# A change to a kernel

A Trainium2 kernel in Tile for eight cores. Each change is traced through the code before it is run; then its result is given, and at the end why.

## The inputs

From the reference program:

~~~python
D_MODEL = 1024
BATCH = 1
SEQ = 512
DEPTH = 2
GRID_W = 64
CTX_LEN = 256
CHUNK = 128
A_GROUPS = 4
A_W = D_MODEL // 2
A_GROUP_DIM = A_W // A_GROUPS
B_HEAD_DIM = 64
B_W = D_MODEL // 2
B_HEADS = B_W // B_HEAD_DIM
WIN_H = 8
WIN_W = 16
MIX_IN = 2 * A_W + 3 * B_W
MIX_OUT = A_W + B_W
CONV_K = 31
CONV_W = D_MODEL
FFN = 4 * D_MODEL
N_EVEN = (DEPTH + 1) // 2
N_ODD = DEPTH // 2
EPS = 1e-6
NEG = -1e30
kernel_name = "hybrid_gmlp_natten_conformer_dit"
_drawn_inputs = setup_float32
def setup_float32(seed: int = 0) -> dict:
    key = jax.random.key(0)
    ks = jax.random.split(key, 24)
    f32 = jnp.float32
    nrm = lambda k, shape, s: jax.random.normal(k, shape, f32) * s
    D = D_MODEL
    return {
        "x": nrm(ks[0], (BATCH, SEQ, D), 1.0),
        "c": nrm(ks[1], (BATCH, D), 1.0),
        "ctx": nrm(ks[2], (BATCH, CTX_LEN, D), 1.0),
        "c_ctx": nrm(ks[3], (D,), 1.0),
        "w_mod": nrm(ks[4], (DEPTH, D, 6 * D), 0.5 * D ** -0.5),
        "b_mod": nrm(ks[5], (DEPTH, 6 * D), 0.02),
        "norm_g": 1.0 + nrm(ks[6], (DEPTH, 2, D), 0.05),
        "w_in": nrm(ks[7], (N_EVEN, D, MIX_IN), D ** -0.5),
        "w_out": nrm(ks[8], (N_EVEN, MIX_OUT, D), MIX_OUT ** -0.5),
        "ln_v_g": 1.0 + nrm(ks[9], (N_EVEN, A_W), 0.05),
        "w_sp": nrm(ks[10], (N_EVEN, A_GROUPS, CHUNK, CHUNK), CHUNK ** -0.5),
        "b_sp": 1.0 + nrm(ks[11], (N_EVEN, A_GROUPS, CHUNK), 0.1),
        "rpb": nrm(ks[12], (N_EVEN, B_HEADS, 2 * WIN_H - 1, 2 * WIN_W - 1), 0.1),
        "w_pw1": nrm(ks[13], (N_ODD, D, 2 * CONV_W), D ** -0.5),
        "b_pw1": nrm(ks[14], (N_ODD, 2 * CONV_W), 0.02),
        "w_dw": nrm(ks[15], (N_ODD, CONV_K, CONV_W), CONV_K ** -0.5),
        "b_dw": nrm(ks[16], (N_ODD, CONV_W), 0.02),
        "ln_c_g": 1.0 + nrm(ks[17], (N_ODD, CONV_W), 0.05),
        "ln_c_b": nrm(ks[18], (N_ODD, CONV_W), 0.02),
        "w_pw2": nrm(ks[19], (N_ODD, CONV_W, D), CONV_W ** -0.5),
        "b_pw2": nrm(ks[20], (N_ODD, D), 0.02),
        "w_ff1": nrm(ks[21], (DEPTH, D, FFN), D ** -0.5),
        "w_ff2": nrm(ks[22], (DEPTH, FFN, D), FFN ** -0.5),
        "final_g": 1.0 + nrm(ks[23], (D,), 0.05),
    }
def setup_float32(seed=0):
    import zlib
    import numpy as np
    out = dict(_drawn_inputs(seed))
    spreads = {}
    factors = {'ctx': 129.424,
     'ln_v_g': 7.194,
     'b_sp': 3.472,
     'rpb': 52.464,
     'b_pw1': 8.0,
     'b_dw': 8.0,
     'ln_c_g': 6.062,
     'ln_c_b': 28.23,
     'b_pw2': 8.0,
     'c_ctx': 8.0}
    for name, (base, spread) in spreads.items():
        noise = np.random.default_rng([zlib.crc32(name.encode()), seed]).standard_normal(out[name].shape)
        drawn = base * np.exp(spread * noise) if base else spread * noise
        out[name] = __import__('jax').numpy.asarray(drawn.astype(out[name].dtype))
    for name, factor in factors.items():
        out[name] = (out[name] * factor).astype(out[name].dtype)
    return out
def setup_inputs():
    return {k: jnp.asarray(v).astype(jnp.bfloat16) for k, v in setup_float32(0).items()}
~~~

## The kernel

This version passes the check below. Parts that the changes do not touch are left out, as marked.

~~~python
import numpy as np
import ml_dtypes
import concourse.tile as tile
from concourse import bass, mybir
F32 = mybir.dt.float32
BF = mybir.dt.bfloat16
ACT = mybir.ActivationFunctionType
OP = mybir.AluOpType
AX = mybir.AxisListType
ALL = ("core_a", "core_b", "hbm")
PAIR = ("core_a", "core_b")
EPS = 1e-6
# ... lines 13 to 30 left out
    bf = ml_dtypes.bfloat16
    ident = np.eye(128)
    oh = np.zeros((128, 64))
# ... lines 34 to 37 left out
    sel = np.zeros((128, 256))
# ... lines 39 to 53 left out
def kernel(tc: tile.TileContext, ins: dict, outs: list) -> None:
    nc = tc.nc
    out = outs[0]
    consts_d = nc.inline_tensor(_constants(), name="own_consts")
    from contextlib import ExitStack
    with ExitStack() as es:
# ... lines 60 to 66 left out
        LNEXP, TANH, GELU = "natural_log_exp_and_others", "exp_and_others", "gelu_apprx_tanh_and_others"
        def table(name):
            act.preload_act_table_set(name)
        def T(shape, dt, name, tag=None):
            return wp.tile(shape, dt, name=name, tag=tag or name, bufs=1)
        def R(shape, dt, name, bufs):
            return wp.tile(shape, dt, name=name, tag=name, bufs=bufs)
        def acc(name):
            return ps.tile([128, 512], F32, name=name, tag="acc", bufs=4)
        def sml(name):
            return ps.tile([128, 512], F32, name=name, tag="sml", bufs=2)
        def tps(name, dt=F32):
            return ps.tile([128, 512 if dt == F32 else 1024], dt, name=name, tag="tps", bufs=2)
        def gate(load, after):
            tc.add_manual_dep(
                load.ins, after.ins.name,
                mybir.DependencyInfo(mybir.DependencyClass.Sync, mybir.DependencyReason.DATA),
                reason="load window",
            )
        r_e0 = T([128, 8, 32], F32, "r_e0")
        r_e1 = T([128, 8, 32], F32, "r_e1")
        r_e2 = T([128, 8, 48], F32, "r_e2")
        r_hx = [T([128, 4, 8, 64], BF, f"r_hx{i}") for i in range(2)]
        r_hc = T([128, 8, 8, 32], BF, "r_hc")
        r_mix = [T([128, 8, 32], BF, f"r_mix{i}") for i in range(2)]
# ... lines 92 to 94 left out
        r_cv = [T([128, 8, 32], BF, f"r_cv{i}") for i in range(2)]
        r_fin = [r_x[i][:].rearrange("p r k t -> p r (k t)") for i in range(2)]
        shared = [r_e0, r_e1, r_e2, r_hc, *r_hx, *r_mix, *r_x, *r_r, *r_rs, *r_cv]
        cst = T([128, 1216], BF, "cst")
        cT = T([128, 2], BF, "cT")
        xrow = T([96, 1024], BF, "xrow")
        stA = T([128, 128], BF, "stA")
        stB = T([66, 128], BF, "stB")
        wm = [T([128, 6144], BF, f"wm{l}") for l in range(2)]
        wi = T([128, 8, 6, 64], BF, "wi")
        rpb = T([15, 31], BF, "rpb")
        wsp = T([128, 128], BF, "wsp")
        bsp = T([64, 128], BF, "bsp")
        lnv = T([64, 1], BF, "lnv")
        wo = T([128, 8, 1024], BF, "wo", "wo")
# ... lines 110 to 120 stand in the diff
        sync.dma_start(out=wm[0][:, 1024:2048], in_=ins["w_mod"][0, :, 1024:2048])
# ... lines 122 to 132 stand in the diff
        pool.dma_start(out=lnv[:], in_=ins["ln_v_g"][0].unsqueeze(1))
        ident = cst[:, 0:128]
        oh = cst[:, 128:192]
        sel = cst[:, 192:448]
        mask = cst[:, 448:1216].rearrange("p (v b r c) -> p v b r c", v=3, b=2, r=8)
        onesm = T([128, 128], BF, "onesm")
# ... lines 139 to 144 stand in the diff
        vt = T([128, 9, 128], BF, "vt")
        ypad = T([128, 542], BF, "ypad")
        dve.memset(qT[0:64, :, :, :], 0.0)
        dve.memset(kT[0:64, :, :], 0.0)
        dve.memset(kcT[0:64, :], 0.0)
        dve.memset(vt[:, :, 0:64], 0.0)
        dve.memset(ypad[:, 0:15], 0.0)
        dve.memset(ypad[:, 527:542], 0.0)
# ... lines 153 to 158 left out
        def exchange(dst, src, pattern, kind):
            sem = next(sems)
            inc = cc.remote_dma_broadcast_einops(dst, src, remote_sem=sem, **{kind: pattern})
            cc.wait_inc(sem, inc, acquire=[dst])
        def gather(dst, src):
            n = len(src.shape) - 1
            f = " ".join("abc"[:n])
            exchange(dst, src, f"R p {f} -> S p R {f}", "repeat")
        def scatter(dst, src):
            n = len(src.shape) - 2
            f = " ".join("abc"[:n])
            exchange(dst, src, f"R p S {f} -> S p R {f}", "rearrange")
        def rsqrt(dst, src, tmp):
            act.activation(tmp, src, ACT.Ln, bias=epsb[0 : tmp.shape[0], :])
            act.activation(dst, tmp, ACT.Exp, scale=-0.5)
        def bc_t(v, n=32):
            return v.unsqueeze(1).to_broadcast([128, 8, n])
        def bc_f(v, n=32):
            return v.unsqueeze(2).to_broadcast([128, 8, n])
        ce = T([128, 2], F32, "ce")
        act.activation(ce[:], cT[:], ACT.Exp, scale=-1.0)
        dve.tensor_scalar(ce[:], ce[:], 1.0, None, OP.add)
        cr = T([128, 2], F32, "cr")
# ... lines 182 to 204 stand in the diff
            pe.transpose(xTv[:, k, :], xn[:, k * 128 : (k + 1) * 128], ident[0:96, 0:96])
        vA_t = tps("vA_t", BF)
# ... lines 207 to 212 stand in the diff
            return mv[:, l * 48 + s * 8 : l * 48 + s * 8 + 8]
        def gain(name, scale, l, s):
            a = T([128, 8], F32, name)
# ... lines 216 to 221 stand in the diff
        dve.tensor_tensor(mv[:, 0:16], m0v[:, :, 0], vA[:, 0:16], OP.add)
# ... lines 223 to 231 stand in the diff
        dve.tensor_tensor(mc[:], m0v[:, :, 1], vA[:, 0:16], OP.add)
# ... lines 233 to 263 stand in the diff
            p = sml("bias_ps")
# ... lines 265 to 272 stand in the diff
            dve.tensor_tensor(
# ... lines 274 to 296 stand in the diff
        f1s = [ins["w_ff1"][l].rearrange("(k p) n -> p k n", p=128) for l in range(2)]
        f2s = [ins["w_ff2"][l].rearrange("(k p) n -> p k n", p=128) for l in range(2)]
        for q in range(2):
            for h in range(2):
                src = ins["w_out"][0, h * 512 + q * 256 : h * 512 + (q + 1) * 256, :].rearrange("(r p) f -> p r f", p=64)
                sync.dma_start(out=wo[h * 64 : (h + 1) * 64, 4 * q : 4 * q + 4, :], in_=src)
        for q in range(2):
            sync.dma_start(out=wf1[0][:, 4 * q : 4 * q + 4, :], in_=f1s[0][:, 4 * q : 4 * q + 4, :])
        uT = T([64, 512], BF, "uT")
        gg = T([128, 4, 128], F32, "gg")
        act.activation(uT[:], uq_ps[0:64, :], ACT.Gelu_apprx_tanh)
# ... lines 308 to 319 stand in the diff
                    g_ps[:, n * 128 : n * 128 + 128], r_hx[k // 4][:, k % 4, 2 * n : 2 * n + 2, :].rearrange("p a b -> p (a b)"),
# ... lines 321 to 331 stand in the diff
            vk4[:, :, 8:56].rearrange("p r (b c) -> p b r c", c=16),
# ... lines 333 to 339 stand in the diff
            s_ps.append(s)
            qb = qT[:, b, :, :].rearrange("p r c -> p (r c)")
            pe.matmul(s[:, 0:256], ident, bias[:, (0, 1, 1, 2)[b], :], start=True, stop=False, skip_group_check=True)
            for blk in range(2):
                pe.matmul(
                    s[:, blk * 128 : blk * 128 + 128], qb,
                    kT[:, :, kcs + 16 * blk : kcs + 16 * blk + 16], start=False, stop=(blk == 1),
# ... lines 347 to 353 stand in the diff
            rs = R([128, 1], F32, "rsum", 4)
# ... lines 355 to 369 stand in the diff
        def values(b):
            kcs = (0, 8, 24, 32)[b]
            vs = [starts.index(kcs), starts.index(kcs + 16), 7, 8]
# ... lines 373 to 381 stand in the diff
        v_ps = tps("v_ps", BF)
        vv = v_ps[:, 0:576].rearrange("p (j c) -> p j c", j=9)
# ... lines 384 to 414 stand in the diff
            bsp[:].unsqueeze(1).to_broadcast([64, 4, 128]), OP.mult, OP.add,
        )
        sgr = sg[:].rearrange("p n (a c) -> p (n a) c", c=64)
# ... lines 418 to 437 stand in the diff
            p = sml("fold_ps")
            for m in range(nm):
                for k in range(8):
                    pe.matmul(
                        p[:, m : m + 1], w[:, k, m * 128 : m * 128 + 128], sh[:, k : k + 1],
                        start=(k == 0), stop=(k == 7),
                    )
# ... lines 445 to 451 stand in the diff
            return b
        bf = [None, None]
        def project(w, src, name):
            ps2 = [tps(f"{name}a"), tps(f"{name}b")]
            for f in range(8):
                for k in range(8):
                    pe.matmul(
# ... lines 459 to 469 stand in the diff
            rt = R([128, 32], F32, "rt", 2)
# ... lines 471 to 492 stand in the diff
                rv = r_r[i][:].rearrange("p r t -> p (r t)")
                for m in range(4):
                    p = acc("ff1_ps")
                    for k in range(8):
                        mm = pe.matmul(
                            p[:, 0:256], wf1[l][:, k, m * 128 : m * 128 + 128], r_x[i][:, :, k, :],
                            start=(k == 0), stop=(k == 7),
                        )
                        if first is None:
                            first = mm
                            loads(first)
                    t = R([128, 256], F32, "ft", 2)
                    dve.tensor_tensor(t[:], p[:, 0:256], rv, OP.mult)
# ... lines 506 to 512 stand in the diff
                p = acc("ff2_ps")
                for m in range(4):
                    pe.matmul(
                        p[:, 0:256], wf2[l][:, m, f * 128 : f * 128 + 128], hid[i][:, m, :],
                        start=(m == 0), stop=(m == 3),
                    )
                pv = p[:, 0:256].rearrange("p (r t) -> p r t", t=32)
                if f % 2:
                    dve.tensor_scalar(snd[i][:, :, f, :], pv, g[:, f : f + 1], None, OP.mult)
                else:
                    act.activation(snd[i][:, :, f, :], pv, ACT.Copy, scale=g[:, f : f + 1])
            def summed(i):
                p = tps("rs_ps")
                for r in range(8):
                    pe.matmul(
                        p[:, 0:256], ident, r_rs[i][:, r].rearrange("p f t -> p (f t)"), start=(r == 0), stop=(r == 7)
                    )
# ... lines 530 to 602 stand in the diff
            for s in (1, 0):
                p = acc("pw1_ps")
# ... lines 605 to 641 stand in the diff
            for k in range(8):
                pe.matmul(st[:, 32:64], onesm[:], csq[:, k, :], start=(k == 0), stop=(k == 7))
            cm = R([128, 64], F32, "cm", 2)
# ... lines 645 to 706 stand in the diff
                pe.transpose(fo_ps[32 * g : 32 * g + 32, (k % 2) * 128 : (k % 2) * 128 + 128], yf[:, k, :], ident)
# ... lines 708 to 714 stand in the diff
~~~

## The check

Each version is built for the chip and then run in the instruction-level simulator with its race detector on. The run must end, and the outputs must be finite and agree with the reference within bounds. A version can fail by a data race, a semaphore race, a deadlock, NaN or inf, wrong values, a read of memory that it has not written, or a refusal by the build. The simulator fills memory that was never written with NaN and refuses most reads of bytes that still belong to an earlier tile. Tile gives a tile its slot at its first write; tiles of one tag take their slots in the order in which the code first writes them, while other ready work may be reordered; a deadlock over slots is found when the kernel is built. The race detector takes semaphore waits and drains, with what follows from them, as order. Queue order serves between TensorE's matmuls and transposes, except in the row-tile case below; on another engine it does not order a compute instruction's write after an earlier compute instruction's read, whatever the distance. It also counts as data races, when nothing orders them, two engines on one PSUM bank and 32-partition quadrant, reads included; two matmuls from different row tiles of one tiling mode into one bank and quadrant; and two Pool instructions in which different Q7 cores both read or both write the same 16 partitions, the cores being counted from each operand's start partition. A wait on an engine's compute instruction covers its earlier compute instructions. Most reads of SBUF or PSUM bytes last written under another tensor's name are refused, padding included.

## Change 1, to the kernel above

~~~diff
--- before.py
+++ after.py
@@ -110,11 +110,10 @@
         wf1 = [T([128, 8, 512], BF, "wf1_0"), None]
         wf2 = [T([128, 4, 1024], BF, "wf2_0"), None]
         wp1 = T([128, 8, 2, 128], BF, "wp1")
-        table(LNEXP)
         pid = sync.partition_id()
         pidx = pid + 1 - 2 * (pid % 2)
         sync.dma_start(out=cT[:, 0:1], in_=ins["c"][0].unsqueeze(1))
-        act.dma_start(out=cT[:, 1:2], in_=ins["c_ctx"][:].unsqueeze(1))
+        sync.dma_start(out=cT[:, 1:2], in_=ins["c_ctx"][:].unsqueeze(1))
         act.dma_start(out=xrow[0:64, :], in_=ins["x"][0])
         act.dma_start(out=xrow[64:96, :], in_=ins["ctx"][0])
         sync.dma_start(out=wm[0][:, 0:1024], in_=ins["w_mod"][0, :, 0:1024])
@@ -122,11 +121,23 @@
         act.dma_start(out=cst[:, 0:128], in_=consts_d[:, 0:128])
         sync.dma_start(out=stA[0:96, :], in_=ins["b_mod"][:, :].rearrange("l (t f) -> (l t) f", f=128))
         sync.dma_start(out=stA[96:128, :], in_=ins["norm_g"][:, :, :].rearrange("l s (t f) -> (l s t) f", f=128))
-        act.dma_start(out=cst[:, 128:1216], in_=consts_d[:, 128:1216])
+        act.dma_start(out=cst[:, 128:448], in_=consts_d[:, 128:448])
+        act.dma_start(out=cst[:, 448:1216], in_=consts_d[:, 448:1216])
+        table(LNEXP)
         win = ins["w_in"][0].rearrange("(k p) n -> p k n", p=128)
         for s, base in enumerate((0, 1024, 2048, 1536, 512)):
             sync.dma_start(out=wi[:, :, s, :], in_=win[:, :, bass.ds(pid * 64 + base, 64)])
         sync.dma_start(out=wi[:, :, 5, :], in_=win[:, :, bass.ds(pidx * 64 + 512, 64)])
+        v8 = lambda ap: ap.rearrange("o (t f) -> (o t) f", f=128)
+        sync.dma_start(out=stB[0:8, :], in_=ins["final_g"][:].rearrange("(t f) -> t f", f=128))
+        sync.dma_start(out=stB[8:16, :], in_=v8(ins["ln_c_g"][:, :]))
+        sync.dma_start(out=stB[16:24, :], in_=v8(ins["ln_c_b"][:, :]))
+        sync.dma_start(out=stB[24:32, :], in_=v8(ins["b_pw2"][:, :]))
+        sync.dma_start(out=stB[32:63, :], in_=ins["w_dw"][0])
+        sync.dma_start(out=stB[63:64, :], in_=ins["b_dw"][:, :])
+        sync.dma_start(
+            out=stB[64:66, :], in_=ins["b_pw1"][0].rearrange("(s f) -> s f", s=2)[:, bass.ds(pid * 128, 128)]
+        )
         pool.dma_start(out=rpb[:], in_=ins["rpb"][0, 0])
         pool.dma_start(out=wsp[:], in_=ins["w_sp"][0, 0])
         pool.dma_start(out=bsp[:], in_=ins["b_sp"][0, 0:1, :].broadcast_to([64, 128]))
@@ -139,6 +150,8 @@
         dve.memset(onesm[:], 1.0 / 1024)
         epsb = T([128, 1], F32, "epsb")
         dve.memset(epsb[:], EPS)
+        tb = T([128, 15, 48], BF, "tb")
+        dve.memset(tb[:], 0.0)
         qT = T([128, 4, 8, 16], BF, "qT")
         kT = T([128, 8, 64], BF, "kT")
         kcT = T([128, 256], BF, "kcT")
@@ -182,23 +195,29 @@
         dve.reciprocal(cr[:], ce[:])
         sc = T([128, 2], BF, "sc")
         dve.tensor_tensor(sc[:], cr[:], cT[:], OP.mult)
-        def mod_partial(l, t0, n, dst, cols):
-            p = acc("mod_ps")
-            pv = p[:, 0 : 2 * n].rearrange("p (n c) -> p n c", c=2)
+        def mod_mm(l, t0, n, p):
+            cols = 1 if t0 or l else 2
             for j in range(n):
                 t = t0 + j
-                pe.matmul(pv[:, j, :], wm[l][:, t * 128 : (t + 1) * 128], sc[:], start=True, stop=True)
-            dve.tensor_copy(dst, pv[:, :, 0:cols])
+                pe.matmul(
+                    p[:, cols * j : cols * j + cols], wm[l][:, t * 128 : (t + 1) * 128], sc[:, 0:cols], start=True, stop=True
+                )
         e0 = T([128, 16, 2], F32, "e0")
-        mod_partial(0, 0, 16, e0[:], 2)
+        e0_ps = acc("mod_ps")
+        mod_mm(0, 0, 16, e0_ps)
+        dve.tensor_copy(e0[:], e0_ps[:, 0:32].rearrange("p (n c) -> p n c", c=2))
         gather(r_e0[:], e0[:].rearrange("p n c -> p (n c)"))
         xsq = T([96, 1024], BF, "xsq", "rl0")
         ssq = T([96, 1], F32, "ssq")
         act.activation(xsq[:], xrow[:], ACT.Square, scale=1.0 / 32, accum_out=ssq[:])
         srs = T([96, 1], F32, "srs")
         rsqrt(srs[:], ssq[:], ssq[:])
+        rp_ps = tps("rp_ps", BF)
+        pe.transpose(rp_ps[0:31, 0:15], rpb[:], ident[0:15, 0:15])
         xn = T([96, 1024], BF, "xn")
         dve.tensor_scalar(xn[:], xrow[:], srs[:], None, OP.mult)
+        rpbT = T([31, 15], BF, "rpbT")
+        dve.tensor_copy(rpbT[:], rp_ps[0:31, 0:15])
         xT_ps = tps("xT_ps", BF)
         xTv = xT_ps[:, 0:768].rearrange("p (k t) -> p k t", k=8)
         for k in range(8):
@@ -207,6 +226,16 @@
         pe.transpose(vA_t[:, 0:128], stA[:], ident)
         vA = T([128, 128], F32, "vA")
         dve.tensor_copy(vA[:], vA_t[:, 0:128])
+        for j in range(2):
+            p = sml("tb_ps")
+            for i in range(24):
+                o = 24 * j + i
+                pe.matmul(p[0:16, i * 15 : i * 15 + 15], oh[0:31, 47 - o : 63 - o], rpbT[:], start=True, stop=True)
+            act.copy(tb[0:16, :, j * 24 : j * 24 + 24], p[0:16, 0:360].rearrange("p (c d) -> p d c", d=15))
+        x0_ps = tps("x0_ps", BF)
+        x0v = x0_ps[:, 0:512].rearrange("p (k t) -> p k t", k=8)
+        for k in range(8):
+            pe.transpose(x0v[:, k, :], xrow[0:64, k * 128 : (k + 1) * 128], ident[0:64, 0:64])
         mv = T([128, 96], F32, "mv")
         mc = T([128, 16], F32, "mc")
         def vec(l, s):
@@ -216,6 +245,11 @@
             o = 96 + l * 16 + s * 8
             dve.scalar_tensor_tensor(a[:], scale, 1.0, vA[:, o : o + 8], OP.add, OP.mult)
             return a
+        def affine(k, dst, src, scale, shift):
+            if k % 3 == 2:
+                act.activation(dst, src, ACT.Identity, bias=shift[:, k : k + 1], scale=scale[:, k : k + 1])
+            else:
+                dve.tensor_scalar(dst, src, scale[:, k : k + 1], shift[:, k : k + 1], OP.mult, OP.add)
         m0 = T([128, 32], F32, "m0")
         dve.tensor_reduce(m0[:], r_e0[:].rearrange("p r f -> p f r"), AX.X, OP.add)
         m0v = m0[:].rearrange("p (n c) -> p n c", c=2)
@@ -223,9 +257,7 @@
         ax = gain("ax", vec(0, 1), 0, 0)
         hx = T([128, 8, 64], BF, "hx")
         for k in range(8):
-            dve.tensor_scalar(
-                hx[:, k, :], xTv[:, k, 0:64], ax[:, k : k + 1], mv[:, k : k + 1], OP.mult, OP.add
-            )
+            affine(k, hx[:, k, :], xTv[:, k, 0:64], ax, mv)
             if k == 3:
                 exchange(r_hx[0][:], hx[:, 0:4, :], "R p k t -> S p k R t", "repeat")
         exchange(r_hx[1][:], hx[:, 4:8, :], "R p k t -> S p k R t", "repeat")
@@ -233,31 +265,12 @@
         ac = gain("ac", mc[:, 8:16], 0, 0)
         hc = T([128, 8, 32], BF, "hc")
         for k in range(8):
-            dve.tensor_scalar(
-                hc[:, k, :], xTv[:, k, 64:96], ac[:, k : k + 1], mc[:, k : k + 1], OP.mult, OP.add
-            )
+            affine(k, hc[:, k, :], xTv[:, k, 64:96], ac, mc)
         gather(r_hc[:], hc[:])
         table(GELU)
-        x0_ps = tps("x0_ps", BF)
-        x0v = x0_ps[:, 0:512].rearrange("p (k t) -> p k t", k=8)
-        for k in range(8):
-            pe.transpose(x0v[:, k, :], xrow[0:64, k * 128 : (k + 1) * 128], ident[0:64, 0:64])
         x0 = [T([128, 8, 32], F32, f"x0{i}", f"xA{i}") for i in range(2)]
         for i in range(2):
-            dve.tensor_copy(x0[i][:], x0v[:, :, 32 * i : 32 * i + 32])
-        rp_ps = tps("rp_ps", BF)
-        pe.transpose(rp_ps[0:31, 0:15], rpb[:], ident[0:15, 0:15])
-        rpbT = T([31, 15], BF, "rpbT")
-        dve.tensor_copy(rpbT[:], rp_ps[0:31, 0:15])
-        tb = T([16, 15, 48], BF, "tb")
-        for j in range(2):
-            p = sml("tb_ps")
-            for i in range(24):
-                o = 24 * j + i
-                pe.matmul(p[0:16, i * 15 : i * 15 + 15], oh[0:31, 47 - o : 63 - o], rpbT[:], start=True, stop=True)
-            dve.tensor_copy(
-                tb[:, :, j * 24 : j * 24 + 24], p[0:16, 0:360].rearrange("p (c d) -> p d c", d=15)
-            )
+            act.copy(x0[i][:], x0v[:, :, 32 * i : 32 * i + 32])
         bias = T([128, 3, 256], BF, "bias")
         def bias_table(v):
             o = (16, 8, 0)[v]
@@ -265,8 +278,7 @@
             for blk in range(2):
                 for qr in range(8):
                     pe.matmul(
-                        p[:, blk * 128 : blk * 128 + 128],
-                        sel[0:16, 112 - 16 * qr : 240 - 16 * qr],
+                        p[:, blk * 128 : blk * 128 + 128], sel[:, 112 - 16 * qr : 240 - 16 * qr],
                         tb[:, 7 - qr : 15 - qr, o + 16 * blk : o + 16 * blk + 16],
                         start=(qr == 0), stop=(qr == 7),
                     )
@@ -274,23 +286,34 @@
                 bias[:, v, :], p[:, 0:256], mask[:, v].rearrange("p b r c -> p (b r c)"), OP.add
             )
         bias_table(0)
+        bias_table(1)
+        vB = T([128, 66], F32, "vB")
+        vB_ps = tps("vB_ps", BF)
+        pe.transpose(vB_ps[:, 0:66], stB[:], ident[0:66, 0:66])
+        dve.tensor_copy(vB[:], vB_ps[:, 0:66])
+        wdh = T([128, 31], F32, "wdh")
+        dve.tensor_scalar(wdh[:], vB[:, 32:63], 0.5, None, OP.mult)
+        diag = T([128, 31, 128], BF, "diag")
+        def taps(a, b):
+            for j in range(a, b):
+                pool.tensor_scalar(diag[:, j, :], ident, wdh[:, j : j + 1], None, OP.mult)
+        taps(0, 12)
         wspT_ps = tps("wspT_ps", BF)
         pe.transpose(wspT_ps[:, 0:128], wsp[:], ident)
         wspT = T([128, 128], BF, "wspT")
         dve.tensor_copy(wspT[:], wspT_ps[:, 0:128])
-        bias_table(1)
         uq_ps, vk_ps, g_ps, kc_ps = acc("uq_ps"), acc("vk_ps"), acc("g_ps"), acc("kc_ps")
-        for kh in range(2):
-            for dst, s in ((uq_ps, 0), (vk_ps, 2)):
-                for k in range(4 * kh, 4 * kh + 4):
-                    m = pe.matmul(
-                        dst[:], wi[:, k, s : s + 2, :].rearrange("p a b -> p (a b)"), r_hx[kh][:, k - 4 * kh, :, :],
-                        start=(k == 0), stop=(k == 7),
-                    )
-                    if k == 0 and s == 0:
-                        first_in = m
-            if kh == 0:
-                bias_table(2)
+        def proj_in(dst, s, kh):
+            for k in range(4 * kh, 4 * kh + 4):
+                m = pe.matmul(
+                    dst[:], wi[:, k, s : s + 2, :].rearrange("p a b -> p (a b)"), r_hx[kh][:, k - 4 * kh, :, :],
+                    start=(k == 0), stop=(k == 7),
+                )
+            return m
+        first_in = proj_in(uq_ps, 0, 0)
+        proj_in(vk_ps, 2, 0)
+        bias_table(2)
+        proj_in(uq_ps, 0, 1)
         ld = sync.dma_start(out=wm[0][:, 2048:4096], in_=ins["w_mod"][0, :, 2048:4096])
         gate(ld, first_in)
         sync.dma_start(out=wm[0][:, 4096:6144], in_=ins["w_mod"][0, :, 4096:6144])
@@ -308,12 +331,6 @@
         dve.tensor_scalar(
             qT[64:128, :, :, :], uq_ps[64:128, :].rearrange("p (r b c) -> p b r c", r=8, b=4), 0.125, None, OP.mult
         )
-        dve.tensor_copy(kT[64:128, :, :].rearrange("p a b -> p (a b)"), vk_ps[64:128, :])
-        for k in range(8):
-            pe.matmul(
-                kc_ps[:, 0:256], wi[:, k, 2:4, :].rearrange("p a b -> p (a b)"), r_hc[:, :, k, :],
-                start=(k == 0), stop=(k == 7),
-            )
         for n in range(4):
             for k in range(8):
                 pe.matmul(
@@ -321,11 +338,32 @@
                     wi[:, k, 4:6, :].rearrange("p a b -> p (a b)"), start=(k == 0), stop=(k == 7),
                 )
         act.activation(gg[:].rearrange("p a b -> p (a b)"), g_ps[:], ACT.Gelu_apprx_tanh)
+        proj_in(vk_ps, 2, 1)
+        gst = T([128, 4, 6], F32, "gst")
+        gmv = T([128, 4, 2], F32, "gmv")
+        gr = T([128, 4], F32, "gr")
+        gn = T([128, 4, 128], BF, "gn")
+        for n in range(4):
+            dve.bn_stats(gst[:, n, :], gg[:, n, :])
+        for n in range(4):
+            dve.bn_aggr(gmv[:, n, :], gst[:, n, :])
+        for k in range(8):
+            pe.matmul(
+                kc_ps[:, 0:256], wi[:, k, 2:4, :].rearrange("p a b -> p (a b)"), r_hc[:, :, k, :],
+                start=(k == 0), stop=(k == 7),
+            )
+        act.copy(kT[64:128, :, :].rearrange("p a b -> p (a b)"), vk_ps[64:128, :])
         table(LNEXP)
+        dve.tensor_copy(kcT[64:128, :], kc_ps[64:128, 0:256])
         starts = [0, 16, 32, 48, 8, 24, 40]
         vf = T([64, 9, 128], BF, "vf")
         vk4 = vk_ps[0:64, :].rearrange("p (r c) -> p r c", c=64)
-        dve.tensor_copy(kcT[64:128, :], kc_ps[64:128, 0:256])
+        grt = T([128, 4], F32, "grt")
+        rsqrt(gr[:], gmv[:, :, 1], grt[:])
+        for n in range(4):
+            pool.tensor_scalar(
+                gn[:, n, :], gg[:, n, :], gmv[:, n, 0:1], gr[:, n : n + 1], OP.subtract, OP.mult
+            )
         act.copy(vf[:, 0:4, :].rearrange("p b (r c) -> p b r c", c=16), vk4.rearrange("p r (b c) -> p b r c", c=16))
         dve.tensor_copy(
             vf[:, 4:7, :].rearrange("p b (r c) -> p b r c", c=16),
@@ -333,7 +371,7 @@
         )
         act.copy(vf[:, 7:9, :], kc_ps[0:64, 0:256].rearrange("p (j t) -> p j t", j=2))
         mixT = [T([128, 8, 32], BF, f"mixT{i}") for i in range(2)]
-        s_ps, pt, rsum, pn, pTs = [], [], [], [], []
+        s_ps, pt, rsum, pn, pTs, os_ = [], [], [], [], [], []
         def scores(b):
             kcs = (0, 8, 24, 32)[b]
             s = acc("s_ps")
@@ -347,7 +385,7 @@
                     skip_group_check=True,
                 )
             pe.matmul(s[:, 256:512], qb, kcT[:], start=True, stop=True, skip_group_check=True)
-        def softmax_a(b):
+        def top(b):
             nm = R([128, 1], F32, "nm", 4)
             dve.tensor_reduce(nm[:], s_ps[b][:], AX.X, OP.max, negate=True)
             p = R([128, 512], BF, "pt", 3)
@@ -355,15 +393,17 @@
             act.activation(p[:], s_ps[b][:], ACT.Exp, bias=nm[:], accum_out=rs[:])
             pt.append(p)
             rsum.append(rs)
-        def softmax_b(b):
+        def normed(b):
             ri = R([128, 1], F32, "rinv", 4)
             dve.reciprocal(ri[:], rsum[b][:])
             q = R([128, 512], BF, "pn", 2)
             dve.tensor_scalar(q[:], pt[b][:], ri[:], None, OP.mult)
+            pn.append(q)
+        def flip(b):
             t = tps("pT_ps", BF)
             tv = t[:, 0:512].rearrange("p (j t) -> p j t", j=4)
             for j in range(4):
-                pe.transpose(tv[:, j, :], q[:, j * 128 : j * 128 + 128], ident)
+                pe.transpose(tv[:, j, :], pn[b][:, j * 128 : j * 128 + 128], ident)
             pT = R([128, 4, 128], BF, "pT", 2)
             act.copy(pT[:], tv)
             pTs.append(pT)
@@ -373,9 +413,11 @@
             o = sml("o_ps")
             for j in range(4):
                 pe.matmul(o[:, 0:128], vt[:, vs[j], :], pTs[b][:, j, :], start=(j == 0), stop=(j == 3))
+            os_.append(o)
+        def mixed(b):
             dve.tensor_copy(
                 mixT[b // 2][64:128, :, 16 * (b % 2) : 16 * (b % 2) + 16],
-                o[64:128, 0:128].rearrange("p (r c) -> p r c", c=16),
+                os_[b][64:128, 0:128].rearrange("p (r c) -> p r c", c=16),
             )
         for b in range(3):
             scores(b)
@@ -384,31 +426,30 @@
         for j in range(9):
             pe.transpose(vv[:, j, :], vf[:, j, :], ident[0:64, 0:64])
         scores(3)
-        softmax_a(0)
-        softmax_a(1)
+        top(0)
+        top(1)
+        e1 = T([128, 32, 1], F32, "e1")
+        e1_ps = sml("e1_ps")
+        mod_mm(0, 16, 32, e1_ps)
+        normed(0)
+        flip(0)
+        top(2)
         dve.tensor_copy(vt[:, :, 64:128], vv)
-        softmax_b(0)
-        gst = T([128, 4, 6], F32, "gst")
-        gmv = T([128, 4, 2], F32, "gmv")
-        gr = T([128, 4], F32, "gr")
-        gn = T([128, 4, 128], BF, "gn")
-        for n in range(4):
-            dve.bn_stats(gst[:, n, :], gg[:, n, :])
-        for n in range(4):
-            dve.bn_aggr(gmv[:, n, :], gst[:, n, :])
-        grt = T([128, 4], F32, "grt")
-        rsqrt(gr[:], gmv[:, :, 1], grt[:])
+        normed(1)
+        flip(1)
+        dve.tensor_copy(e1[:], e1_ps[:, 0:32].unsqueeze(2))
+        gather(r_e1[:], e1[:].rearrange("p a b -> p (a b)"))
+        top(3)
         values(0)
-        softmax_a(2)
-        softmax_b(1)
-        values(1)
-        for n in range(4):
-            pool.tensor_scalar(
-                gn[:, n, :], gg[:, n, :], gmv[:, n, 0:1], gr[:, n : n + 1], OP.subtract, OP.mult
-            )
+        normed(2)
+        mixed(0)
         sp_ps = sml("sp_ps")
         for n in range(4):
             pe.matmul(sp_ps[:, n * 128 : n * 128 + 128], gn[:, n, :], wspT[:], start=True, stop=True)
+        flip(2)
+        values(1)
+        normed(3)
+        mixed(1)
         sg = T([64, 4, 128], BF, "sg")
         dve.scalar_tensor_tensor(
             sg[:], sp_ps[0:64, :].rearrange("p (n q) -> p n q", q=128), lnv[:],
@@ -418,20 +459,17 @@
         ur = uT[:].rearrange("p (r c) -> p r c", c=64)
         dve.tensor_tensor(mixT[0][0:64, :, :], sgr[:, :, 0:32], ur[:, :, 0:32], OP.mult)
         scatter(r_mix[0][:], mixT[0][:])
-        softmax_a(3)
-        softmax_b(2)
-        e1 = T([128, 32, 1], F32, "e1")
-        mod_partial(0, 16, 32, e1[:], 1)
-        gather(r_e1[:], e1[:].rearrange("p a b -> p (a b)"))
         dve.tensor_tensor(mixT[1][0:64, :, :], sgr[:, :, 32:64], ur[:, :, 32:64], OP.mult)
+        flip(3)
         values(2)
-        softmax_b(3)
+        mixed(2)
         values(3)
+        mixed(3)
         scatter(r_mix[1][:], mixT[1][:])
         m1 = T([128, 32], F32, "m1")
         dve.tensor_reduce(m1[:], r_e1[:].rearrange("p r f -> p f r"), AX.X, OP.add)
         dve.tensor_tensor(mv[:, 16:48], m1[:], vA[:, 16:48], OP.add)
-        def fold_in(l, s, g, w, nm, name, half=None):
+        def fold_in(l, s, g, w, nm, name, on_act):
             a = gain(f"a{name}", vec(l, s + 1), l, g)
             sh = T([128, 8], BF, f"sh{name}")
             dve.tensor_copy(sh[:], vec(l, s))
@@ -445,7 +483,7 @@
             b = T([128, nm], F32, f"b{name}")
             dve.tensor_copy(b[:], p[:, 0:nm])
             for k in range(8):
-                if k % 4 == 3:
+                if k < on_act:
                     act.activation(w[:, k, :], w[:, k, :], ACT.Copy, scale=a[:, k : k + 1])
                 else:
                     dve.tensor_scalar(w[:, k, :], w[:, k, :], a[:, k : k + 1], None, OP.mult)
@@ -459,11 +497,13 @@
                         ps2[f // 4][:, (f % 4) * 32 : (f % 4) * 32 + 32], w[:, k, f * 128 : f * 128 + 128],
                         src[:, k, :], start=(k == 0), stop=(k == 7),
                     )
-            return [ps2[f // 4][:, (f % 4) * 32 : (f % 4) * 32 + 32] for f in range(8)]
-        def send_tokens(i, x, pay):
+            return ps2
+        def send_tokens(i, pay):
             gather(r_x[i][:], pay[:])
             sq = R([128, 8, 32], BF, "sq", 2)
             act.activation(sq[:], pay[:], ACT.Square)
+            return sq
+        def send_scales(i, sq):
             p = sml("st_ps")
             for k in range(8):
                 pe.matmul(p[:, 0:32], onesm[:], sq[:, k, :], start=(k == 0), stop=(k == 7))
@@ -471,22 +511,30 @@
             rr = R([128, 32], F32, "rr", 2)
             rsqrt(rr[:], p[:, 0:32], rt[:])
             gather(r_r[i][:], rr[:])
+        def gated_residual(i, banks, g, x, xo):
+            pay = R([128, 8, 32], BF, "pay", 2)
+            tmp = R([128, 8, 32], F32, "tmp", 2)
+            for h in range(2):
+                s = slice(4 * h, 4 * h + 4)
+                dve.tensor_tensor(
+                    tmp[:, s, :], banks[h][:, 0:128].rearrange("p (f t) -> p f t", t=32),
+                    g[:, s].unsqueeze(2).to_broadcast([128, 4, 32]), OP.mult,
+                )
+                dve.tensor_tensor(pay[:, s, :], tmp[:, s, :], x[:, s, :], OP.add)
+            sq = send_tokens(i, pay)
+            pool.tensor_tensor(xo[:], tmp[:], x[:], OP.add)
+            return sq
         x1 = [T([128, 8, 32], F32, f"x1{i}", f"xB{i}") for i in range(2)]
         x2 = [T([128, 8, 32], F32, f"x2{i}", f"xA{i}") for i in range(2)]
         xb = [T([128, 8, 32], F32, f"xb{i}", f"xB{i}") for i in range(2)]
         x3 = [T([128, 8, 32], F32, f"x3{i}", f"xA{i}") for i in range(2)]
-        def out_proj(i):
-            y = project(wo, r_mix[i], "y_ps")
-            pay = R([128, 8, 32], BF, "pay", 2)
-            for f in range(8):
-                dve.scalar_tensor_tensor(pay[:, f, :], y[f], vec(0, 2)[:, f : f + 1], x0[i][:, f, :], OP.mult, OP.add)
-            send_tokens(i, None, pay)
-            for f in range(8):
-                dve.scalar_tensor_tensor(x1[i][:, f, :], y[f], vec(0, 2)[:, f : f + 1], x0[i][:, f, :], OP.mult, OP.add)
-        out_proj(0)
-        bf[0] = fold_in(0, 3, 1, wf1[0], 4, "f0")
-        out_proj(1)
-        def ffn(l, x, filler, loads):
+        bf[0] = fold_in(0, 3, 1, wf1[0], 4, "f0", 5)
+        sq0 = gated_residual(0, project(wo, r_mix[0], "y_ps"), vec(0, 2), x0[0], x1[0])
+        y1 = project(wo, r_mix[1], "y_ps")
+        send_scales(0, sq0)
+        sq1 = gated_residual(1, y1, vec(0, 2), x0[1], x1[1])
+        taps(12, 20)
+        def ffn(l, loads, pre, mid, after0, after1):
             hid = [T([128, 4, 256], BF, f"hid{l}{i}", f"hid{i}") for i in range(2)]
             first = None
             for i in range(2):
@@ -506,7 +554,7 @@
                     rl = R([128, 256], BF, "rl", 2)
                     act.activation(rl[:], t[:], ACT.Relu, bias=bf[l][:, m : m + 1])
                     dve.tensor_tensor(hid[i][:, m, :], rl[:], rl[:], OP.mult)
-                    filler(4 * i + m)
+                    pre(4 * i + m)
             g = vec(l, 5)
             snd = [T([128, 8, 8, 32], BF, f"snd{l}{i}", f"snd{i}") for i in range(2)]
             def ff2(i, f):
@@ -530,73 +578,71 @@
                 return p[:, 0:256].rearrange("p (f t) -> p f t", t=32)
             for f in range(8):
                 ff2(0, f)
+                if f == 3:
+                    mid()
             scatter(r_rs[0][:], snd[0][:])
-            for f in range(8):
+            for f in range(6):
                 ff2(1, f)
+            p = summed(0)
+            ff2(1, 6)
+            st = after0(p)
+            ff2(1, 7)
             scatter(r_rs[1][:], snd[1][:])
-            return summed
-        v8 = lambda ap: ap.rearrange("o (t f) -> (o t) f", f=128)
-        vB = T([128, 66], F32, "vB")
+            return after1(st, summed)
         gB = T([128, 8], F32, "gB")
         gH = T([128, 8], F32, "gH")
-        wdh = T([128, 31], F32, "wdh")
         bgt = T([128, 1], F32, "bgt")
         bat = T([128, 1], F32, "bat")
-        diag = T([128, 31, 128], BF, "diag")
         e2 = T([128, 48, 1], F32, "e2")
-        bp = []
+        wp2 = T([128, 8, 1024], BF, "wp2", "wo")
+        p2 = ins["w_pw2"][0].rearrange("(k p) n -> p k n", p=128)
+        def load_p2(q):
+            return sync.dma_start(out=wp2[:, 2 * q : 2 * q + 2, :], in_=p2[:, 2 * q : 2 * q + 2, :])
         def loads0(first):
             ld = sync.dma_start(out=wf2[0][:], in_=f2s[0])
             gate(ld, first)
-            sync.dma_start(out=stB[0:8, :], in_=ins["final_g"][:].rearrange("(t f) -> t f", f=128))
-            sync.dma_start(out=stB[8:16, :], in_=v8(ins["ln_c_g"][:, :]))
-            sync.dma_start(out=stB[16:24, :], in_=v8(ins["ln_c_b"][:, :]))
-            sync.dma_start(out=stB[24:32, :], in_=v8(ins["b_pw2"][:, :]))
-            sync.dma_start(out=stB[32:63, :], in_=ins["w_dw"][0])
-            sync.dma_start(out=stB[63:64, :], in_=ins["b_dw"][:, :])
-            sync.dma_start(
-                out=stB[64:66, :], in_=ins["b_pw1"][0].rearrange("(s f) -> s f", s=2)[:, bass.ds(pid * 128, 128)]
-            )
             sync.dma_start(out=wm[1][:, 0:3072], in_=ins["w_mod"][1, :, 0:3072])
             sync.dma_start(out=wm[1][:, 3072:6144], in_=ins["w_mod"][1, :, 3072:6144])
             p1 = ins["w_pw1"][0].rearrange("(k p) (s n) -> p k s n", p=128, s=2)
-            for s in range(2):
-                sync.dma_start(out=wp1[:, :, s, :], in_=p1[:, :, s, bass.ds(pid * 128, 128)])
-        def filler0(j):
-            if j == 3:
-                vB_ps = tps("vB_ps", BF)
-                pe.transpose(vB_ps[:, 0:66], stB[:], ident[0:66, 0:66])
-                dve.tensor_copy(vB[:], vB_ps[:, 0:66])
-                dve.tensor_scalar(wdh[:], vB[:, 32:63], 0.5, None, OP.mult)
-            if j >= 4:
-                for t in range(8 * (j - 4), min(8 * (j - 4) + 8, 31)):
-                    dve.tensor_scalar(diag[:, t, :], ident, wdh[:, t : t + 1], None, OP.mult)
-        summed = ffn(0, x1, filler0, loads0)
-        mod_partial(1, 0, 48, e2[:], 1)
-        gather(r_e2[:], e2[:].rearrange("p a b -> p (a b)"))
-        m2 = T([128, 48], F32, "m2")
-        dve.tensor_reduce(m2[:], r_e2[:].rearrange("p r f -> p f r"), AX.X, OP.add)
-        dve.tensor_tensor(mv[:, 48:96], m2[:], vA[:, 48:96], OP.add)
-        def residual(i, x, xo, name):
-            p = summed(i)
+            for t in range(2):
+                sync.dma_start(out=wp1[:, :, t, :], in_=p1[:, :, t, bass.ds(pid * 128, 128)])
+            load_p2(0)
+        def pre0(j):
+            if j == 1:
+                taps(20, 31)
+            if j == 7:
+                p = sml("e2_ps")
+                mod_mm(1, 0, 48, p)
+                dve.tensor_copy(e2[:], p[:, 0:48].unsqueeze(2))
+                gather(r_e2[:], e2[:].rearrange("p a b -> p (a b)"))
+        def mid0():
+            m2 = T([128, 48], F32, "m2")
+            dve.tensor_reduce(m2[:], r_e2[:].rearrange("p r f -> p f r"), AX.X, OP.add)
+            dve.tensor_tensor(mv[:, 48:96], m2[:], vA[:, 48:96], OP.add)
+            bp = fold_in(1, 0, 0, wp1[:].rearrange("p k s n -> p k (s n)"), 2, "p1", 0)
+            dve.tensor_tensor(gB[:], vec(1, 2), vB[:, 24:32], OP.mult)
+            dve.tensor_scalar(gH[:], vec(1, 2), 0.5, None, OP.mult)
+            dve.tensor_tensor(bat[:], bp[:, 0:1], vB[:, 64:65], OP.add)
+            dve.tensor_tensor(bgt[:], bp[:, 1:2], vB[:, 65:66], OP.add)
+            dve.tensor_scalar(bgt[:], bgt[:], 0.5, None, OP.mult)
+        def residual(i, p, x, xo):
             pay = R([128, 8, 32], BF, "pay", 2)
             dve.tensor_tensor(pay[:], p, x[:], OP.add)
-            send_tokens(i, None, pay)
+            sq = send_tokens(i, pay)
             dve.tensor_tensor(xo[:], p, x[:], OP.add)
-        residual(0, x1[0], x2[0], "x2")
-        bp = fold_in(1, 0, 0, wp1[:].rearrange("p k s n -> p k (s n)"), 2, "p1")
-        dve.tensor_tensor(gB[:], vec(1, 2), vB[:, 24:32], OP.mult)
-        dve.tensor_scalar(gH[:], vec(1, 2), 0.5, None, OP.mult)
-        dve.tensor_tensor(bat[:], bp[:, 0:1], vB[:, 64:65], OP.add)
-        dve.tensor_tensor(bgt[:], bp[:, 1:2], vB[:, 65:66], OP.add)
-        dve.tensor_scalar(bgt[:], bgt[:], 0.5, None, OP.mult)
-        residual(1, x1[1], x2[1], "x2")
-        table(TANH)
-        for i in range(2):
-            dve.tensor_tensor(xb[i][:], x2[i][:], bc_f(gB[:]), OP.add)
-        wp2 = T([128, 8, 1024], BF, "wp2", "wo")
-        p2 = ins["w_pw2"][0].rearrange("(k p) n -> p k n", p=128)
+            return sq
+        def after0_0(p):
+            return residual(0, p, x1[0], x2[0])
+        def after1_0(sq, summed):
+            send_scales(0, sq)
+            sq1 = residual(1, summed(1), x1[1], x2[1])
+            for i in range(2):
+                pool.tensor_tensor(xb[i][:], x2[i][:], bc_f(gB[:]), OP.add)
+            return sq1
+        sq1 = ffn(0, loads0, pre0, mid0, after0_0, after1_0)
         yv = ypad[:, 15:527].rearrange("p (r c) -> p r c", c=64)
+        wf1[1] = T([128, 8, 512], BF, "wf1_1", "wm0")
+        wf2[1] = T([128, 4, 1024], BF, "wf2_1", "wm1")
         for i in range(2):
             rv = r_r[i][:].rearrange("p r t -> p (r t)")
             pw = []
@@ -605,37 +651,47 @@
                 for k in range(8):
                     mm = pe.matmul(p[:, 0:256], wp1[:, k, s, :], r_x[i][:, :, k, :], start=(k == 0), stop=(k == 7))
                     if i == 0 and s == 1 and k == 0:
-                        for q in range(4):
-                            ld = sync.dma_start(out=wp2[:, 2 * q : 2 * q + 2, :], in_=p2[:, 2 * q : 2 * q + 2, :])
+                        for q in range(2):
+                            ld = sync.dma_start(out=wf1[1][:, 4 * q : 4 * q + 4, :], in_=f1s[1][:, 4 * q : 4 * q + 4, :])
                             if q == 0:
                                 gate(ld, mm)
+                        for q in range(1, 4):
+                            load_p2(q)
+                pw.append(p)
+            if i == 0:
+                send_scales(1, sq1)
+                table(TANH)
+            glu = []
+            for j, p in enumerate(pw):
                 t = R([128, 256], F32, "ft", 2)
                 dve.tensor_tensor(t[:], p[:, 0:256], rv, OP.mult)
                 o = R([128, 256], BF, "glu", 2)
-                if s == 1:
+                if j == 0:
                     act.activation(o[:], t[:], ACT.Tanh, bias=bgt[:], scale=0.5)
                 else:
                     act.activation(o[:], t[:], ACT.Identity, bias=bat[:])
-                pw.append(o)
+                glu.append(o)
             dve.scalar_tensor_tensor(
-                yv[:, :, 32 * i : 32 * i + 32], pw[0][:].rearrange("p (r t) -> p r t", t=32), 1.0,
-                pw[1][:].rearrange("p (r t) -> p r t", t=32), OP.add, OP.mult,
+                yv[:, :, 32 * i : 32 * i + 32], glu[0][:].rearrange("p (r t) -> p r t", t=32), 1.0,
+                glu[1][:].rearrange("p (r t) -> p r t", t=32), OP.add, OP.mult,
             )
         table(LNEXP)
-        def conv(i):
-            p = acc("cv_ps")
-            for j in range(31):
+        cvp = [acc("cv_ps") for i in range(2)]
+        def conv(i, a, b):
+            for j in range(a, b):
                 pe.matmul(
-                    p[:, 0:256], diag[:, j, :], ypad[:, j : j + 512].rearrange("p (r c) -> p r c", c=64)[:, :, 32 * i : 32 * i + 32],
+                    cvp[i][:, 0:256], diag[:, j, :],
+                    ypad[:, j : j + 512].rearrange("p (r c) -> p r c", c=64)[:, :, 32 * i : 32 * i + 32],
                     start=(j == 0), stop=(j == 30),
                 )
-            cv = R([128, 8, 32], BF, "cv", 2)
-            act.activation(cv[:].rearrange("p r t -> p (r t)"), p[:, 0:256], ACT.Identity, bias=vB[:, 63:64])
-            scatter(r_cv[i][:], cv[:])
-        def conv_tail(i):
+            if b == 31:
+                cv = R([128, 8, 32], BF, "cv", 2)
+                act.activation(cv[:].rearrange("p r t -> p (r t)"), cvp[i][:, 0:256], ACT.Identity, bias=vB[:, 63:64])
+                scatter(r_cv[i][:], cv[:])
+        def conv_stats(i):
             v = r_cv[i]
             csq = R([128, 8, 32], BF, "sq", 2)
-            first = act.activation(csq[:], v[:], ACT.Square)
+            act.activation(csq[:], v[:], ACT.Square)
             st = sml("cst_ps")
             for k in range(8):
                 pe.matmul(st[:, 0:32], onesm[:], v[:, k, :], start=(k == 0), stop=(k == 7))
@@ -645,62 +701,57 @@
             dve.tensor_copy(cm[:], st[:, 0:64])
             cvr = R([128, 32], F32, "cvr", 2)
             dve.tensor_tensor(cvr[:], cm[:, 0:32], cm[:, 0:32], OP.mult)
+            z = R([128, 8, 32], F32, "z", 2)
+            dve.tensor_tensor(z[:], v[:], bc_t(cm[:, 0:32]), OP.subtract)
             dve.tensor_tensor(cvr[:], cm[:, 32:64], cvr[:], OP.subtract)
             dve.tensor_scalar(cvr[:], cvr[:], 0.0, None, OP.max)
             crs = R([128, 32], F32, "rr", 2)
             rt = R([128, 32], F32, "rt", 2)
             rsqrt(crs[:], cvr[:], rt[:])
             table(TANH)
-            z = R([128, 8, 32], F32, "z", 2)
-            dve.tensor_tensor(z[:], v[:], bc_t(cm[:, 0:32]), OP.subtract)
+            dve.tensor_tensor(z[:], z[:], bc_f(vB[:, 8:16]), OP.mult)
             dve.tensor_tensor(z[:], z[:], bc_t(crs[:]), OP.mult)
-            dve.tensor_tensor(z[:], z[:], bc_f(vB[:, 8:16]), OP.mult)
             dve.tensor_tensor(z[:], z[:], bc_f(vB[:, 16:24]), OP.add)
             zt = R([128, 8, 32], F32, "zt", 1)
             act.activation(zt[:], z[:], ACT.Tanh, scale=0.5)
             table(LNEXP)
             sl = R([128, 8, 32], BF, "sl", 2)
             dve.scalar_tensor_tensor(sl[:], zt[:], 1.0, z[:], OP.add, OP.mult)
-            y = project(wp2, sl, "y2_ps")
-            pay = R([128, 8, 32], BF, "pay", 2)
-            for f in range(8):
-                dve.scalar_tensor_tensor(pay[:, f, :], y[f], gH[:, f : f + 1], xb[i][:, f, :], OP.mult, OP.add)
-            send_tokens(i, None, pay)
-            for f in range(8):
-                dve.scalar_tensor_tensor(x3[i][:, f, :], y[f], gH[:, f : f + 1], xb[i][:, f, :], OP.mult, OP.add)
-            return first
-        conv(0)
-        conv(1)
-        first = conv_tail(0)
-        wf1[1] = T([128, 8, 512], BF, "wf1_1", "wm0")
-        wf2[1] = T([128, 4, 1024], BF, "wf2_1", "wm1")
-        for q in range(2):
-            ld = sync.dma_start(out=wf1[1][:, 4 * q : 4 * q + 4, :], in_=f1s[1][:, 4 * q : 4 * q + 4, :])
-            if q == 0:
-                gate(ld, first)
-        bf[1] = fold_in(1, 3, 1, wf1[1], 4, "f1")
-        conv_tail(1)
+            return sl
+        conv(0, 0, 31)
+        bf[1] = fold_in(1, 3, 1, wf1[1], 4, "f1", 0)
+        conv(1, 0, 18)
+        sl0 = conv_stats(0)
+        conv(1, 18, 31)
+        y0 = project(wp2, sl0, "y2_ps")
+        sl1 = conv_stats(1)
+        sq0 = gated_residual(0, y0, gH, xb[0], x3[0])
+        y1 = project(wp2, sl1, "y2_ps")
+        send_scales(0, sq0)
+        sq1 = gated_residual(1, y1, gH, xb[1], x3[1])
         def loads1(first):
             ld = sync.dma_start(out=wf2[1][:], in_=f2s[1])
             gate(ld, first)
-        summed = ffn(1, x3, lambda j: None, loads1)
         ov = out[0].rearrange("(r h t) (g f) -> h g t r f", h=2, t=32, g=4)
-        for i in range(2):
-            p = summed(i)
+        def last_a(i, p):
             x4 = R([128, 8, 32], F32, "z", 2)
             dve.tensor_tensor(x4[:], p, x3[i][:], OP.add)
             sq = R([128, 8, 32], BF, "sq", 2)
             act.activation(sq[:], x4[:], ACT.Square)
+            xg = R([128, 8, 32], F32, "tmp", 2)
+            dve.tensor_tensor(xg[:], x4[:], bc_f(vB[:, 0:8]), OP.mult)
+            return sq, xg
+        def last_b(i, sq, xg):
             st = sml("st_ps")
             for k in range(8):
                 pe.matmul(st[:, 0:32], onesm[:], sq[:, k, :], start=(k == 0), stop=(k == 7))
             rt = R([128, 32], F32, "rt", 2)
             rr = R([128, 32], F32, "rr", 2)
             rsqrt(rr[:], st[:, 0:32], rt[:])
-            xg = R([128, 8, 32], F32, "xg", 2)
-            dve.tensor_tensor(xg[:], x4[:], bc_f(vB[:, 0:8]), OP.mult)
-            yf = R([128, 8, 32], BF, "yf", 2)
+            yf = R([128, 8, 32], BF, "pay", 2)
             dve.tensor_tensor(yf[:], xg[:], bc_t(rr[:]), OP.mult)
+            return yf
+        def last_c(i, yf):
             fo_ps = tps("fo_ps", BF)
             for k in range(8):
                 g = k // 2
@@ -708,7 +759,15 @@
             fo = R([128, 256], BF, "fo", 2)
             act.copy(fo[:], fo_ps[:, 0:256])
             gather(r_fin[i], fo[:])
-        for i in range(2):
             for g in range(4):
-                eng = (sync, act)[g % 2]
+                eng = (sync, act)[g % 2] if i else sync
                 eng.dma_start(out=ov[i, g], in_=r_fin[i][32 * g : 32 * g + 32, :, :])
+        def after0_1(p):
+            return last_a(0, p)
+        def after1_1(st, summed):
+            yf0 = last_b(0, *st)
+            p1 = summed(1)
+            last_c(0, yf0)
+            last_c(1, last_b(1, *last_a(1, p1)))
+        none = lambda *a: None
+        ffn(1, loads1, lambda j: send_scales(1, sq1) if j == 0 else None, none, after0_1, after1_1)
~~~

### Trace

1. The diff, hunk by hunk.
 - Loads: `table(LNEXP)` moves later; `cT[:, 1:2]` moves to sync; the `cst` load splits at 448; the seven `stB` loads move to the start.
 - `tb` becomes [128, 15, 48] with a memset.
 - `mod_partial` becomes `mod_mm`, with 1 or 2 columns per tile (tags acc, sml).
 - `rp_ps`, `tb_ps` and `x0_ps` move up (tags tps, sml); `affine` sends k = 2 and 5 to ScalarE.
 - `bias_table` contracts over 128 rows; `vB`, `wdh` and the first `diag` taps move up, the taps to Pool.
 - Input projections become `proj_in`; the gate statistics move up.
 - Attention splits into `top`, `normed`, `flip`, `values`, `mixed`; `e1` moves up.
 - `fold_in` takes `on_act`; `send_tokens` loses its scale part to `send_scales`; `gated_residual` is new.
 - `ffn` takes `pre`, `mid`, `after0`, `after1`; weight loads, conv and the final stage are reordered; `yf` takes tag pay and `xg` tag tmp.

2. Constants and `stB`. `cst` is loaded as 0:128, 128:448 and 448:1216, which covers `oh`, `sel` and `mask`. The `stB` rows are 0:8, 8:16, 16:24, 24:32, 32:63, 63 and 64:66, all 66 before the transpose into `vB_ps`. No gap.

3. `tb` and `sel`. Does the 128-row contraction read unwritten rows? `dve.memset(tb[:], 0.0)` covers all rows, then `act.copy(tb[0:16, ...])` fills columns 0:24 and 24:48. `cst` is fully loaded, so the added products are a constant times zero. Closed by the memset.

4. `mod_mm`. For (0, 0, 16), cols = 2 and the last output is columns 30:32, read as 0:32. For (0, 16, 32), cols = 1 and the last is column 31; for (1, 0, 48) it is 47. Each matmul is a whole group with `start=True`, so cleared bits in the bank harm no open sum: the Trainium skill's PSUM page says `first_mm` clears bits and not data.

5. tps slots (2). First writes run `rp_ps`, `xT_ps`, `vA_t`, `x0_ps`, `vB_ps`, `wspT_ps`. `vA_t` needs the `rpbT` copy and `x0_ps` the `vA` copy; `xT_ps` is held until the hx and hc reads of `xTv`, which need only `e0`'s matmuls, already issued. `vB_ps` needs those reads or the two `x0` copies, and `wspT_ps` whichever slot is freed next. No cycle.

6. acc slots (4): `mod_ps`, uq, vk, g, kc, then four scores. kc needs the e0 copy; scores 0 to 3 between them need the uT/qT, kT/vf, gg and kcT/vf readers, all issued earlier or independent of the scores. vk stays open across the g matmuls, but in its own bank.

7. sml slots (2) in attention: `e1_ps`, o0, `sp_ps`, o1, o2, o3. `sp_ps` needs the e1 copy, o1 needs `mixed(0)`, o2 needs `mixed(1)`, o3 needs the sg read. All of those come first in the code.

8. Pool work. `taps` reads `ident` and `wdh` and writes `diag`, all in SBUF from partition 0; calls cover 0:12, 12:20 and 20:31, so all 31. `pool.tensor_tensor(xo[:], tmp[:], x[:], OP.add)` reads SBUF only. The Trainium skill's GPSIMD page bars PSUM, and none is touched; each Q7 core keeps its own 16 partitions.

9. Remote reuse of receive buffers. May a second `r_x[0]` arrive while a core still reads the first? It is sent from `after0_0`, behind `summed(0)`, which waits for `r_rs[0]` from every core; each core sends that after `ff2(0, 7)`, which needs all of `hid[0]` and so every ff1 read of `r_x[0]`. The third `r_x` send follows the conv exchange, and conv reads both halves of `ypad`. `r_fin` follows `r_rs` of layer 1. Ordered.

10. The split of `send_tokens`. The old function ended each call with `gather(r_r[i][:], rr[:])`; now only `send_scales` does that, so each producer of `sq` needs a caller. The pairs by hand:
 - Layer 0, i = 0: `sq0 = gated_residual(0, ...)`, then `send_scales(0, sq0)` after `y1`. Present.
 - Layer 0, i = 1: `sq1 = gated_residual(1, y1, vec(0, 2), x0[1], x1[1])`, followed by `taps(12, 20)` and `def ffn`. No call follows there.
 - After ffn 0, i = 0: `send_scales(0, sq)` in `after1_0`, with the argument named `sq0`/`sq` by position. Present.
 - After ffn 0, i = 1: `send_scales(1, sq1)` inside the pw1 loop at i == 0, where `sq1` is now the result of `ffn(0, ...)`. Present.
 - After conv, i = 0: `send_scales(0, sq0)`. Present.
 - After conv, i = 1: `lambda j: send_scales(1, sq1) if j == 0 else None` passed to `ffn(1, ...)`. Present.

 In `after1_0` the parameter is spelled `sq` and the call is `send_scales(0, sq)`.

11. Is the missing call hidden in a hook of ffn 0? `pre0(j)` acts at j == 1 (`taps(20, 31)`) and at j == 7 (`mod_mm(1, 0, 48, p)` and the `r_e2` gather); its j == 0 does nothing. `loads0` issues only DMAs, `mid0` folds w_pw1, and `after0_0` calls `residual(0, ...)`. The `ffn` body between the hunks is printed and holds no `send_scales`. So nothing gathers into `r_r[1]` before the layer-0 feed-forward.

12. Who reads it? In `ffn(0)`, i = 1: `rv = r_r[i][:].rearrange("p r t -> p (r t)")`, then for m = 0..3 `dve.tensor_tensor(t[:], p[:, 0:256], rv, OP.mult)`. At the first trip, all 256 float32 values per partition of `r_r[1]` are read. The first gather into `r_r[1]` comes in the pw1 stage, after this. The old `out_proj(1)` wrote it through `send_tokens(1, ...)`. Lines 153 to 158 may prepare the `shared` tiles and are left out; no printed line writes `r_r[1]` earlier. Its tile has its own name as tag, so no earlier tile's data stands there. The read finds never-written bytes, which the simulator fills with NaN, and they go on through `t`, Relu and `hid[1]`.

13. Remaining places. Tag sq: the third `sq` needs `sq0`'s slot, freed by `send_scales(0, sq0)`; the unread `sq1` blocks nothing. Tag pay: `yf` has the same shape and type. `wf1[1]` takes wm0 after the e1 matmuls and `wf2[1]` takes wm1 after the e2 matmuls. The conv accumulators are two acc banks held across `fold_in`, which uses sml. Nothing earlier fails.

14. Weighing. Slots, banks and remote reuse close on the printed lines. The dropped scale exchange for the second half in layer 0 is met on every schedule and every core: `r_r[1]` is read before anything has written it. The forecast is a failure as a read of never-written memory; the same fault could be reported as NaN on the way, or as wrong values if the left-out lines zero the shared tiles.

Verdict before the run: it reads memory that it has not written, or goes out of bounds (chance of passing: 4 in 100).

### Result

The version read memory that it had not written, or went out of bounds.

~~~text
concourse.bass_interp.WorkerFailure: Worker process crashed during simulation: 1 (exit code 1), 2 (exit code 1), 3 (exit code 1), 6 (exit code 1), 8 (exit code 1)
Worker 1 raised RuntimeError: Attempt to read data for sbuf tensor r_r1_113 (id: 17) accessed memory that's uninitialized
(The other workers' errors are in this exception's `raised`, and on stderr.)
~~~

## Trying a fix

Steps 10 to 12 found this: "sbuf tensor r_r1_113" is `r_r[1]`, read by the first feed-forward's `rv` before any gather wrote it. The repair must supply `send_scales(1, sq1)`; `pre0` at j == 0 matches the call that layer 1 makes.

~~~diff
--- before.py
+++ after.py
@@ -609,4 +609,6 @@
             load_p2(0)
         def pre0(j):
+            if j == 0:
+                send_scales(1, sq1)
             if j == 1:
                 taps(20, 31)
~~~

`pre0(0)` runs in the i = 0 half, before the i = 1 reads, and `sq1` still names the first projection's squares, since `ffn(0, ...)` has not returned. The call adds one `sml` bank, one `rt` and one `rr`, all released by their readers. The next send into `r_r[1]` follows `r_rs[1]` from every core, so no peer is overwritten. The exchange count returns to the old one. The remaining risk is a later fault that the crash hid. Chance of passing: 86 in 100.

The patched version passed the check.

The run confirms that the added call closes the refused read and that no later fault was hidden behind it; the patched version was not run on a chip. The patch cures the fault: the scales are computed and exchanged again. The split stays, and the other printed `send_scales` calls need no mending. That the exchange could sit only at j == 0 is not shown, and no hunk of the change was tested alone.

## Why change 1 failed

The deciding rule is the check's own: a VectorE instruction's read of SBUF that was never written is refused. Nor does `cc.wait_inc` supply a write: it announces a count, and later accesses of the buffers in its `acquire=` wait for it. Before the change, `send_tokens(1, ...)` in `out_proj(1)` ended with the scale gather. A chip would multiply by whatever bytes lie in `r_r[1]`, and the feed-forward would be wrong (not run).

The trace in hindsight. The forecast was right. Steps 10 to 12 decided it: producers paired with callers, hooks searched, the first reader found. Step 10 is false in "with the argument named `sq0`/`sq` by position": in `after1_0` the argument is `sq` alone, as that step's last line says. Recounted and right: 66 `stB` rows, 31 taps, 256 values of `r_r[1]`, last columns 31, 31 and 47. The result settles the doubt of step 12 over the left-out lines: they did not initialise `r_r[1]`. Step 14's alternatives, NaN or wrong values, did not occur, and the end of step 12 did not happen either: the read itself was refused, so no NaN went on through `t`, Relu and `hid[1]`. Step 5 is too narrow in "which need only `e0`'s matmuls": the hx and hc reads also need the `r_e0` exchange and the `vA` copy, both earlier in the code, so its conclusion stands. Step 13 is false in "two acc banks held across `fold_in`": `conv(0, 0, 31)` fills and reads out `cvp[0]` before `fold_in`, and `cvp[1]` is first written after it; what is held is `cvp[1]` across `conv_stats(0)`, which takes its PSUM tile from sml, so no harm follows. Steps 5 to 9 leaned partly on left-out lines for slots and remote order; the patched version keeps those orders and passed.

To carry over. When a helper that computed and sent is split in two, list every call of the old helper and find for each the call of the second half, placed before the first reader of what it sends, hooks and callbacks included.
